# A change to a kernel

A Trainium2 kernel in raw Bass. Each change is traced through the code before it is run; then its result is given, and at the end why.

## The inputs

From the reference program:

~~~python
D_MODEL = 1024
BATCH = 1
SEQ = 256
DEPTH = 2
MEM_LEN = 256
MLA_HEADS = 8
MLA_NOPE = 64
MLA_ROPE = 32
MLA_V = 64
Q_LORA = 384
KV_LORA = 256
ROPE_THETA = 10000.0
Q_BLOCK = 128
HG_HEADS = 4
HG_KDIM = 128
HG_VDIM = 128
HG_CHUNK = 64
MEM_HEADS = 4
MEM_HDIM = 128
D_FF = 2816
N_BRANCH = 3
NORM_EPS = 1e-6
MLA_QK = MLA_NOPE + MLA_ROPE
HG_K = HG_HEADS * HG_KDIM
HG_V = HG_HEADS * HG_VDIM
MEM_W = MEM_HEADS * MEM_HDIM
IN_SPLITS = (Q_LORA, KV_LORA, MLA_ROPE, HG_K, HG_K, HG_V, HG_V, MEM_W, N_BRANCH * D_MODEL)
D_IN = sum(IN_SPLITS)
HEAD_DIM = 64
NSA_HEADS = 8
NSA_GROUPS = 2
CMP_BLOCK = 32
CMP_STRIDE = 16
CMP_HIDDEN = 256
SEL_BLOCK = 64
SEL_TOPK = 8
NSA_WINDOW = 512
SWA_HEADS = 8
SWA_GROUPS = 2
SWA_WINDOW = 128
FOX_HEADS = 8
FOX_GATE_BIAS = 3.0
REL_BUCKETS = 32
REL_MAX_DIST = 128
LN_EPS = 1e-5
DN_ALPHA = (2 * DEPTH) ** 0.25
DN_BETA = (8 * DEPTH) ** -0.25
W_A = NSA_HEADS * HEAD_DIM
KV_A = NSA_GROUPS * HEAD_DIM
W_B = SWA_HEADS * HEAD_DIM
def setup_inputs(seed=0):
    out = dict(first_inputs(seed))
    for name, value in second_inputs(seed + 1).items():
        if name != "x":
            out[name + "_2"] = value
    return out
def setup_inputs(seed=0):
    import zlib
    import numpy as np
    out = dict(_drawn_inputs(seed))
    spreads = {}
    factors = {'ffn1_norm': 4.455,
     'mix_norm': 3.771,
     'q_lat_norm': 8.0,
     'kv_lat_norm': 8.0,
     'hg_out_norm': 6.675,
     'mem_norm': 8.0,
     'ffn2_norm': 4.956,
     'final_norm': 2.764,
     'cmp_pe_k_2': 8.0,
     'cmp_pe_v_2': 7.47,
     'cmp_k_w1_2': 3.446,
     'cmp_k_w2_2': 3.462,
     'swa_sinks_2': 8.0,
     'fox_b_f_2': 64.0,
     'b_gate_2': 64.0}
    for name, (base, spread) in spreads.items():
        noise = np.random.default_rng([zlib.crc32(name.encode()), seed]).standard_normal(out[name].shape)
        drawn = base * np.exp(spread * noise) if base else spread * noise
        out[name] = __import__('jax').numpy.asarray(drawn.astype(out[name].dtype))
    for name, factor in factors.items():
        out[name] = (out[name] * factor).astype(out[name].dtype)
    return out
~~~

## The kernel

This version passes the check below. Parts that the changes do not touch are left out, as marked.

~~~python
from contextlib import ExitStack, contextmanager
import numpy as np
import concourse.bass as bass
from concourse import mybir
F32 = mybir.dt.float32
F32R = mybir.dt.float32r
I32 = mybir.dt.int32
ALU = mybir.AluOpType
ACT = mybir.ActivationFunctionType
AX = mybir.AxisListType.X
ALL = slice(None)
P = 128
S = 256
TT = S // P
D = 1024
KD = D // P
DEPTH = 2
F = 2816
FT = F // P
NEG = -1.0e30
LOW = -1.0e29
PIECE = 1024
R = 6
PIECES = (218, 213)
LAYERS = 2 * DEPTH
ALL_PIECES = DEPTH * sum(PIECES)
FFN_PIECES = 3 * FT
_FFN = [PIECE] * FFN_PIECES
WIDTHS = [_FFN + [PIECE] * 8 + [704] * 8 + [PIECE] * 24 + [0] * 6 + [PIECE] * 40 + _FFN,
          _FFN + [PIECE] * 17 + [832] * 4 + [PIECE] * 8 + [0, 0, PIECE, PIECE] * 4 + [PIECE] * 36 + _FFN]
MERGED = 20
FILL1 = {("level", i): [4 + i] for i in range(8)} | {
    ("ho", 0): [12, 13], ("mla", "start"): [14, 15, 16, 17], ("mla", 0): [18], ("mla", 1): [19], ("mla", 2): [20],
    ("mla", 3): [21], ("mem", 0): [22], ("mem", 1): [23]}
FILL2 = {("sc", 0): [8, 9]} | {(("slc", "win", "swa", "fox")[n // 4], n % 4): [10 + n] for n in range(14)}
assert sum(FILL1.values(), []) == list(range(4, 24)) and sum(FILL2.values(), []) == list(range(8, 24))
assert all(len(w) == n for w, n in zip(WIDTHS, PIECES))
NC_COLS = 128 + 256 + 256 + 16 + 32 + 8
NP_COLS = 512
SB_END = 229344
GROUP = 4
HIDDEN = 6
BRANCHES = (("mla", "hg", "mem"), ("nsa", "swa", "fox"))
STEPS1 = [("mla", hb, qt) for hb in range(2) for qt in range(TT)] + [("mem", 0, qt) for qt in range(TT)]
STEPS2 = [(name, hb, qt) for name in ("slc", "win", "swa", "fox") for hb in range(2) for qt in range(TT)]
TAIL = 3
# ... lines 47 to 52 stand in the diff
        self.count, self.labels = 0, {}
    def up(self, label=None, by=1):
        self.count += by
        if label is not None:
            k = named(self.places, label)
            assert k not in self.labels, (self.name, label)
            self.labels[k] = self.count
        return self.sem, by
    def value(self, v):
        return self.sem, v
    def after(self, label):
        old = self.book.get(self.name)
        return (self.sem, 1) if old is None else (self.sem, old[1][named(self.places, label)])
def named(places, label):
    return label if isinstance(label, tuple) and label[0] in ("piece", "norm", "y") else (places["layer"], label)
class Signals(dict):
    def __init__(self, nc, ctx, book, places):
        super().__init__()
        self.nc, self.ctx, self.book, self.places = nc, ctx, book, places
    def __missing__(self, name):
        sem = self.ctx.enter_context(self.nc.semaphore("s_" + name.replace(" ", "_")))
        self[name] = Signal(name, sem, self.book, self.places)
        return self[name]
    def counts(self):
        return {n: (s.count, s.labels) for n, s in self.items()}
def build(nc, a, new):
    dry = new()
    emit(nc, a, emit(dry, declare(dry), {}))
INPUTS = {
    "x": ((S, D), F32), "mem": ((S, D), F32), "pos": ((1, S), I32),
    "weights": ((ALL_PIECES, P, PIECE), F32), "params": ((2 * DEPTH, P, NP_COLS), F32),
    "rows": ((1 + 6 * DEPTH, 2, D), F32), "consts": ((P, NC_COLS), F32), "masks": ((P, 7 * P), I32),
    "onehots": ((32, 512), F32), "relb": ((32, 16), F32), "relmask": ((16, 512), F32),
}
def declare(nc):
    a = {n: nc.dram_tensor("in_" + n, s, t, kind="ExternalInput").ap() for n, (s, t) in INPUTS.items()}
    a["out"] = nc.dram_tensor("out_x", (S, D), F32, kind="ExternalOutput").ap()
    return a
def emit(nc, a, book):
    places = {"layer": 0}
    nc.disable_value_cache = True
    rel_dram = nc.dram_tensor("rel_by_distance", (COPIES, SPREAD), F32).ap()
    mem_dram = nc.dram_tensor("memory_transposed", (P, KD * S), F32).ap()
    with ExitStack() as ctx:
        sig = Signals(nc, ctx, book, places)
        def sb(name, shape, dt=F32):
            return ctx.enter_context(nc.sbuf_tensor(name, shape, dt))
        psA = ctx.enter_context(nc.psum_tensor("psA", [P, 2, 512], F32))
        psY = ctx.enter_context(nc.psum_tensor("psY", [P, 4, 512], F32))
        psT = ctx.enter_context(nc.psum_tensor("psT", [P, 2, 512], F32))
        BANK = {f"A{i}": psA[:, i, :] for i in range(2)}
# ... lines 104 to 117 stand in the diff
        hT = tuple(nc.alloc_sbuf_tensor_at(n, [P, HIDDEN, S], F32R, offset=steps + 4 * i * HIDDEN * S)
                   for i, n in enumerate(("hT_upper", "hT_rest")))
        ring = nc.alloc_sbuf_tensor_at("ring", [P, R, PIECE], F32, offset=slots)
        rest = nc.alloc_sbuf_tensor_at("rest", [P, R, PIECE], F32R, offset=slots)
        OT = nc.alloc_sbuf_tensor_at("OT", [P, 6, 4, S], F32, offset=overlay)
        turned_parts = (nc.alloc_sbuf_tensor_at("OT_upper", [P, 3, 4, S], F32R, offset=overlay),
                        nc.alloc_sbuf_tensor_at("OT_rest", [P, 3, 4, S], F32R, offset=overlay + 4 * 3 * 4 * S))
        par = sb("par", [P, NP_COLS])
        third = sb("Sc_third", [P, 4, S])
        sil = sb("sil", [P, 2, S])
        cst = sb("cst", [P, NC_COLS])
        st = sb("st", [P, 148])
        ident, CM, ones = cst[:, 0:128], cst[:, 128:384], cst[:, 384:640]
        invf, sgn, half = cst[:, 640:641], cst[:, 641:642], cst[:, 642:650]
        quarters, own_block = cst[:, 656:688], cst[:, 688:696]
        lnr = G[:, 0:8, :].rearrange("p a b -> p (a b)").rearrange("p (a b) -> p a b", a=2)
        xf = xn[:, :, :].rearrange("p a b -> p (a b)")
        memTg = OT[:, 0:2, :, :].rearrange("p a b c -> p (a b) c")
        memory_parts = (nc.alloc_sbuf_tensor_at("memory_upper", [P, KD, S], F32R, offset=overlay + 4 * KD * S),
                        nc.alloc_sbuf_tensor_at("memory_rest", [P, KD, S], F32R, offset=overlay))
        cn = xf[:, 0:1280].rearrange("p (t n) -> p t n", t=2)
        rotary = xf[:, 1280:1792].rearrange("p (t n) -> p t n", t=2)
        ARENA = 15132
        arena = sb("arena", [P, ARENA])
        used = [0]
        def take(*shape):
            n = int(np.prod(shape))
            v = arena[:, used[0]:used[0] + n]
            used[0] += n
            assert used[0] <= ARENA, used[0]
            if len(shape) == 2:
                v = v.rearrange("p (a b) -> p a b", a=shape[0])
            if len(shape) == 3:
                v = v.rearrange("p (a b c) -> p a b c", a=shape[0], b=shape[1])
            return v
        KT = take(8, S)
        QT = take(8, S)
        QM = take(4, S)
        KM = take(4, S)
        QH, KH, GC = (OT[:, i, :, :] for i in range(3))
        Am = take(2, 4, P)
        Aoff = take(4, P)
# ... lines 160 to 178 left out
        mergedB = take(KD, S)
# ... lines 180 to 204 left out
        def spread(ap, shape):
            return ap.broadcast_to(shape)
# ... lines 207 to 253 left out
        def ffn_base(f):
            return (0, after_mix())[f]
        def up_pieces(j):
            return 2 * GROUP if j == GROUP else 14 + 3 * (j - 5) if j < FT - 2 else 59 + 2 * (j - FT + 2)
        def loaded(h):
            return sig[f"place {h % R} loaded"].sem, 16 * (h // R + 1)
        def gates(place):
            return (FILL2 if second() else FILL1).get(place, [])
        def gate_piece(n):
            if second():
                return 97 + 4 * (n // 2) + n % 2 if n < 8 else 111 + n - 8
            return 102 + n if n < 4 else 112 + n - 4
        def width(h):
            first = DEPTH * PIECES[0]
            return WIDTHS[0][h % PIECES[0]] if h < first else WIDTHS[1][(h - first) % PIECES[1]]
        def split_upto(state, h, split):
            while state["split"] < min(base() + h + 1, ALL_PIECES):
                if width(state["split"]):
                    split(state["split"])
                state["split"] += 1
        assert nc.sbuf_base <= steps
        block = ctx.enter_context(nc.Block())
        @block.tensor
        def _(pe):
            state = {"piece": 0, "free": [], "A": 0}
            def mm(out, lhsT, rhs, start, stop, up=None):
                i = pe.matmul(out, lhsT, rhs, start=start, stop=stop)
                if up is not None:
                    i.then_inc(*up)
                elif state["free"]:
                    h = state["free"].pop(0)
                    i.then_inc(sig[f"place {h % R} emptied"].sem, 1)
            def piece():
                h = state["piece"]
                state["piece"] += 1
                if width(h):
                    pe.wait_ge(*sig["upper parts"].after(("piece", h)))
                    return upper[:, h % R, :], rest[:, h % R, :]
                pe.wait_ge(*loaded(h))
                return (ring[:, h % R, :],)
            def passes():
                yield 0, 0, True, False
                yield 0, 1, False, False
# ... lines 297 to 308 stand in the diff
                return tuple(p[index] for p in parts)
            def shaped(parts, n, pattern, **kw):
                return tuple(p[:, 0:n].rearrange(pattern, **kw) for p in parts)
            def next_a():
                state["A"] ^= 1
                return f"A{state['A'] ^ 1}"
            def turn(bank, label, tiles, src_ready=None):
                if src_ready is not None:
                    pe.wait_ge(*src_ready)
                out = fill(pe, bank, label)
                at_col = 0
                for n, t in enumerate(tiles):
                    i = pe.transpose(out[0:t.shape[1], at_col:at_col + P], t, ident)
                    at_col += P
                    if n == len(tiles) - 1:
                        i.then_inc(*filled(label))
                    elif state["free"]:
                        i.then_inc(sig[f"place {state['free'].pop(0) % R} emptied"].sem, 1)
            def turn_half(norm, tt):
                src = x if norm >= 3 * DEPTH else xn
                for h in range(2):
                    turn(f"T{h}", ("norm", norm, tt, h), [src[:, tt, (4 * h + q) * P:(4 * h + q + 1) * P] for q in range(4)],
                         scaled(norm, tt, h))
            def wait_half(norm, tt):
                for h in range(2):
                    pe.wait_ge(*taken(("norm", norm, tt, h)))
            def by_halves(label, norm, banks):
                turn_half(norm, 0)
                out = fill(pe, banks[0], label + (0,))
                parts = []
                for i in range(4):
                    if i < 3:
                        pe.wait_ge(*sig["residual's upper parts"].after(("norm", norm, 0, ("first", 0, 1)[i])))
                    h = state["piece"]
                    parts.append((h, shaped(piece(), PIECE, "p (k c) -> p k c", k=2)))
                    for q in range(2):
                        mm(out, xT[0][:, 2 * i + q, 0:P], parts[i][1][0][:, q], (i, q) == (0, 0), False)
                wait_half(norm, 0)
                for i in range(4):
                    for q in range(2):
                        mm(out, xT[1][:, 2 * i + q, 0:P], parts[i][1][0][:, q], False, False)
                for i in range(4):
                    pe.wait_ge(*sig["rest parts"].after(("piece", parts[i][0])))
                    for q in range(2):
                        mm(out, xT[0][:, 2 * i + q, 0:P], parts[i][1][1][:, q], False, (i, q) == (3, 1),
# ... lines 354 to 356 left out
                for i in range(4):
                    if i < 3:
                        pe.wait_ge(*sig["residual's upper parts"].after(("norm", norm, 1, ("first", 0, 1)[i])))
                    for w, v in ((0, 0), (1, 0), (0, 1)):
                        if (w, v) == (0, 1) and i % 2 == 0:
                            pe.wait_ge(*taken(("norm", norm, 1, i // 2)))
                        for q in range(2):
                            last = (i, v, q) == (3, 1, 1)
                            mm(out, xT[v][:, 2 * i + q, P:S], parts[i][1][w][:, q], (i, w, v, q) == (0, 0, 0, 0), last,
                               filled(label + (1,)) if last else None)
                    state["free"].append(parts[i][0])
            def tail(label, ys, lhs, ready):
                parts = []
                for t in range(TT):
                    for i in range(TAIL):
                        if t == 0:
                            h = state["piece"]
                            parts.append((h, piece()))
                            pe.wait_ge(*ready(i))
                        h, s = parts[i]
                        end = i == TAIL - 1
                        order = [(n, w, v) for n in range(2) for w, v in ((0, 0), (0, 1), (1, 0))]
                        for n, w, v in order if end else sorted(order, key=lambda o: o[1]):
                            if (t, n, w) == (0, 0, 1):
                                pe.wait_ge(*sig["rest parts"].after(("piece", h)))
                            last = end and w == 1
                            mm(ys[2 * t + n], lhs(v, i, t), s[w][:, n * 512:(n + 1) * 512], False, last,
                               filled(label + (2 * t + n,)) if last else None)
                        if t == 1:
                            state["free"].append(h)
            def features(label, n_tiles, rhs, kt, w):
                for n in range(0, n_tiles, 2):
                    lab = (label, n // 2)
                    out = fill(pe, next_a(), lab)
                    for j in range(2):
                        for k in range(kt):
                            mm(out[:, j * S:(j + 1) * S], w(n + j, k), rhs(k), k == 0, k == kt - 1,
                               filled(lab) if j == 1 and k == kt - 1 else None)
            def by_features(label, banks, rhs=None, into=None):
                rhs = xT if rhs is None else rhs
                for n in range(banks):
                    lab = (label, n)
                    out = fill(pe, into[n] if into else next_a(), lab)
                    for j in range(2):
                        s = shaped(piece(), PIECE, "p (k c) -> p k c", k=KD)
# ... lines 402 to 404 left out
            def gate(pieces):
                for n in pieces:
                    lab, j = ("gate", n // 2), n % 2
                    if j == 0:
                        state["gate bank"] = fill(pe, f"Y{2 + n // 2 % 2}", lab)
                    assert state["piece"] == base() + gate_piece(n)
                    s = shaped(piece(), PIECE, "p (k c) -> p k c", k=KD)
                    by_parts(state["gate bank"][:, j * S:(j + 1) * S], s, filled(lab) if j == 1 else None)
                    free()
            def by_tokens(label, width, lhs=None, between={}, banks=None):
                lhs = xT if lhs is None else lhs
                banks = banks or [next_a(), next_a()]
                outs = [fill(pe, banks[t], (label, t)) for t in range(TT)]
                for h in range(4):
                    if h in between:
                        between[h]()
                    s = shaped(piece(), 2 * width, "p (k c) -> p k c", k=2)
                    for w, v, first, last in passes():
                        for t in range(TT):
                            for q in range(2):
                                k = 2 * h + q
                                mm(outs[t][:, 0:width], lhs[v][:, k, t * P:(t + 1) * P], s[w][:, q, 0:width], first and k == 0,
                                   last and k == KD - 1, filled((label, t)) if last and k == KD - 1 else None)
                    free()
            def ffn(f, norm, also={}):
                by_halves(("ag", f), norm, ["A0", "A1"])
                outs = [fill(pe, f"Y{t}", ("bg", f, t)) for t in range(TT)]
                for i in range(4):
                    s = shaped(piece(), PIECE, "p (k c) -> p k c", k=2)
                    for w, v, first, last in passes():
                        for t in range(TT):
                            for q in range(2):
                                mm(outs[t], xT[v][:, 2 * i + q, t * P:(t + 1) * P], s[w][:, q], first and (i, q) == (0, 0),
                                   last and (i, q) == (3, 1), filled(("bg", f, t)) if last and (i, q) == (3, 1) else None)
                    free()
                def turn_group():
                    for t in range(TT):
                        turn(f"T{t}", ("hg", f, t), [O[:, t, j * P:(j + 1) * P] for j in range(GROUP)], taken(("bg", f, t)))
                def up(j, between=None):
                    lab = ("ab", f, j)
                    out = fill(pe, f"A{j % 2}", lab)
                    for v in range(2):
                        s = shaped(piece(), PIECE, "p (k c) -> p k c", k=KD)
                        by_parts(out[:, v * S:(v + 1) * S], s, filled(lab) if v == 1 else None)
                        free()
                        if v == 0 and between is not None:
                            between()
                y = ("y", norm + 1)
                ys = []
                def ready(j):
                    if j < GROUP:
                        return taken(("hg", f, 1))
                    return taken(("ab", f, j))
                def down(j):
                    s = piece()
                    pe.wait_ge(*ready(j))
                    if j == 0:
                        pe.wait_ge(*taken(("hg", f, 0)))
# ... lines 463 to 471 stand in the diff
                    down(j)
                for j in range(GROUP + 1, FT):
                    up(j)
                    if j < FT - TAIL + 1:
                        down(j - 1)
                    if j in also:
                        also[j]()
                tail(y, ys, lambda v, i, t: hT[v][:, (FT - TAIL + i) % HIDDEN, t * P:(t + 1) * P],
                     lambda i: ready(FT - TAIL + i))
                state["A"] = 0
            def attention(q, k, v, extra, before, between, opening):
                todo = steps_here()
                def scores(n):
                    name, hb, qt = todo[n]
                    if n in before:
                        before[n]()
                    w = key_tiles(name, qt) * P
                    labs = [("s", name, hb, qt, b) for b in range(2)]
                    if not second():
                        for b, lab in enumerate(labs):
                            out = fill(pe, f"A{b}", lab)
                            for j in range(2):
                                h = 4 * hb + 2 * b + j
                                mm(out[:, j * S:j * S + w], q[name](h, qt), k[name](h, w), True, True,
                                   filled(lab) if j == 1 else None)
                        return
                    outs = [fill(pe, f"A{b}", lab) for b, lab in enumerate(labs)]
                    for j in range(2):
                        products = [[(q[name](4 * hb + 2 * j + b, qt), k[name](4 * hb + 2 * j + b, w))] +
                                    (extra[name](4 * hb + 2 * j + b, qt, w) if name in extra else []) for b in range(2)]
                        for i in range(len(products[0])):
                            end = i == len(products[0]) - 1
                            for b in range(2):
                                mm(outs[b][:, j * S:j * S + w], *products[b][i], i == 0, end, filled(labs[b]) if end and j else None)
                def turn_by_halves(n):
                    name, hb, qt = todo[n]
                    pe.wait_ge(*sig["weights"].after((name, hb, qt)))
                    labs = [("pt", name, hb, qt, r) for r in range(2)]
                    outs = [fill(pe, f"T{r}", lab) for r, lab in enumerate(labs)]
                    tiles = [(kt, j) for kt in range(key_tiles(name, qt)) for j in range(4)]
                    for i, (kt, j) in enumerate(tiles):
                        for r in range(2):
                            half = slice(64 * r, 64 * r + 64)
# ... lines 515 to 517 left out
                            elif state["free"]:
                                t.then_inc(sig[f"place {state['free'].pop(0) % R} emptied"].sem, 1)
                def rest(n):
# ... lines 521 to 536 left out
                    for j in range(4):
                        for kt in range(key_tiles(name, qt)):
                            end = kt == key_tiles(name, qt) - 1
                            for side in sides:
                                mm(out[side, j * dv:(j + 1) * dv], PT[:, n % 2, kt, j, side], v[name](4 * hb + j, kt), kt == 0, end,
                                   filled(lab) if j == 3 and end and side is sides[-1] else None)
                opening(scores)
                for n in range(len(todo)):
                    if n + 2 < len(todo):
                        scores(n + 2)
                    rest(n)
# ... lines 548 to 550 left out
            def branch_product(i):
# ... lines 552 to 555 left out
                s = shaped(piece(), PIECE, "p (k c) -> p k c", k=4)
                lab = ("wo", br, n)
                out = fill(pe, ("A0", "A1", "Y2")[i] if i < 3 else next_a(), lab)
                for j in range(2):
                    for w, v, first, last in passes():
                        for k in range(4):
                            mm(out[:, j * S:(j + 1) * S], s[w][:, k, j * P:(j + 1) * P], turned_parts[v][:, br, k],
                               first and k == 0, last and k == 3, filled(lab) if last and j == 1 and k == 3 else None)
                free()
            def merge(norm, made=1):
                last = BRANCHES[second()][2]
                for i in range(made, 12):
                    if i == 2:
                        turn_o(last, lambda qt: taken(("o", last, 0 if last == "mem" else 1, qt)))
                    branch_product(i)
                y = ("y", norm)
                ys = [fill(pe, f"Y{b}", y + (b,)) for b in range(4)]
                for k in range(KD - TAIL):
                    if k % 2 == 0:
                        pe.wait_ge(*sig["merged parts"].after(k // 2))
                    s = piece()
                    for w, v, first, last in passes():
                        for b in range(4):
                            mm(ys[b], xT[v][:, k, (b // 2) * P:(b // 2 + 1) * P],
                               s[w][:, (b % 2) * 512:(b % 2 + 1) * 512], first and k == 0, False)
                    free()
                tail(y, ys, lambda v, i, t: xT[v][:, KD - TAIL + i, t * P:(t + 1) * P],
                     lambda i: sig["merged parts"].after((KD - TAIL + i) // 2))
# ... lines 584 to 587 left out
            def relative():
                pe.wait_ge(*sig["rel tables"].value(16 * 3))
                mm(fill(pe, "T0", "rel")[0:16, :], relb, onehot, True, True, filled("rel"))
            def block1(l):
# ... lines 592 to 595 left out
                pe.wait_ge(*sig["memory rest"].after(0))
# ... lines 597 to 602 left out
                for k in range(KD):
                    s = piece()
                    for w, v, first, last in passes():
                        for t in range(TT):
                            lhsT = xT[v][:, k, t * P:(t + 1) * P]
                            mm(outs[t][:, 0:384], lhsT, s[w][:, 0:384], first and k == 0, last and k == KD - 1,
                               filled(("c", t)) if last and k == KD - 1 else None)
                            mm(outs[2 + t][:, 0:320], lhsT, s[w][:, 384:704], first and k == 0, last and k == KD - 1,
                               filled(("c", 2 + t)) if last and k == KD - 1 else None)
# ... lines 612 to 632 left out
                s, = shaped(piece(), PIECE, "p (k c) -> p k c", k=2)
                features("uk", 4, lambda k: cT[:, 3 + k, :], 2, lambda n, k: s[:, k, n * P:(n + 1) * P])
                free()
                s, = shaped(piece(), PIECE, "p (k c) -> p k c", k=2)
                for t in range(TT):
                    out = fill(pe, next_a(), ("uv", t))
                    for k in range(2):
                        mm(out, cT[:, 3 + k, t * P:(t + 1) * P], s[:, k, :], k == 0, k == 1,
# ... lines 641 to 645 left out
                for t in range(TT):
                    lab = ("diag", t)
                    out = fill(pe, next_a(), lab)
                    for h in range(4):
                        for z in range(0, P, 32):
                            c = slice(t * P + z, t * P + z + 32)
                            mm(out[z:z + 32, h * P + z:h * P + z + 32], KH[:, h, c], QH[:, h, c], True, True,
                               filled(lab) if h == 3 and z == 96 else None)
                for i in range(8):
# ... lines 655 to 657 left out
                    if i < 7:
                        for t in range(TT):
                            lab = ("level", i, t)
                            out = fill(pe, next_a(), lab)
                            for h in range(4):
                                c = tl[:, h, t * P:(t + 1) * P]
                                o = out[:, h * P:(h + 1) * P]
                                if i == 6:
                                    mm(o[0:64, 64:P], c[:, 0:64], c[:, 64:P], True, True, filled(lab) if h == 3 else None)
                                    continue
                                w = 32 if i < 5 else 64
                                for z in range(0, P, w):
                                    mm(o[z:z + w, z:z + w], c[:, z:z + w], c[:, z:z + w], True, True,
                                       filled(lab) if z + w == P and h == 3 else None)
                    else:
                        lab = ("level", i, 0)
                        out = fill(pe, next_a(), lab)
                        for h in range(4):
                            mm(out[:, h * P:(h + 1) * P], tl[:, h, 0:P], tl[:, h, P:S], True, True,
                               filled(lab) if h == 3 else None)
                if state["A"]:
                    state["A"] = 0
# ... lines 680 to 683 left out
                for t in range(TT):
                    lab = ("ho", t)
                    out = fill(pe, f"Y{t}", lab)
                    for h in range(4):
                        o = out[:, h * P:(h + 1) * P]
                        v = lambda s: VH[:, s, h * P:(h + 1) * P]
                        last = filled(lab) if h == 3 else None
                        if t == 0:
                            mm(o, Am[:, 0, h, :], v(0), True, True, last)
                        else:
                            mm(o, Aoff[:, h, :], v(0), True, False)
                            mm(o, Am[:, 1, h, :], v(1), False, True, last)
# ... lines 696 to 724 left out
            def block2(l):
# ... lines 726 to 734 left out
                s = shaped(piece(), PIECE, "p (k c) -> p k c", k=KD)
# ... lines 736 to 741 left out
                def quarter_sums(z, between=None):
# ... lines 743 to 745 left out
                    for q in range(4):
                        s, = shaped(piece(), PIECE, "p (l c) -> p l c", l=4)
                        for c in range(4):
                            mm(out[32 * c:32 * c + 32, 0:S], ZB[:, 4 * q + c, :], s[:, c, :], q == 0, q == 3,
                               filled(lab) if q == 3 and c == 3 else None)
                        free()
                        if q % 2:
                            first = 4 * (z == "v") + q - 1
                            gate([first])
                            if q == 1 and between is not None:
                                between()
                            gate([first + 1])
# ... lines 758 to 760 left out
                    adding = quarters if z == "k" else quarters.unsqueeze(1).broadcast_to([P, 4, 32])
                    w = 32 if z == "k" else P
                    for m in range(2):
                        mm(out[:, w * m:w * m + w], ZS[:, z == "v", m * P:(m + 1) * P], adding, True, True,
                           filled(lab) if m == 1 else None)
                def compressed_keys():
                    pe.wait_ge(*taken(("cmp", "k")))
                    out = fill(pe, "Y1", ("cmp out", "k"))
                    for m in range(2):
                        mm(out[:, 0:32], par[:, 56 + m * P:56 + (m + 1) * P], HC[:, m, :], m == 0, m == 1,
# ... lines 771 to 773 left out
                state["A"] = 0
                for n in (("qa", 0), ("qa", 1), ("cmp out", "k"), ("cmp sums", "k"), ("cmp sums", "v")):
                    pe.wait_ge(*taken(n))
                for qt in range(TT):
# ... lines 778 to 780 left out
                    for i in range(4):
                        mm(out[:, i * 32:(i + 1) * 32], QA[:, i, qt * P:(qt + 1) * P], both, True, True,
# ... lines 783 to 785 left out
                for m in range(2):
                    mm(out[:, 0:64], HV[:, m, :], par[:, 312 + m * 64:312 + (m + 1) * 64],
# ... lines 788 to 794 left out
                def compressed_out(qt):
# ... lines 796 to 799 left out
                    mm(out, PT[:, qt, 0, 0, :], flatten(VC), True, True, filled(lab))
# ... lines 801 to 814 left out
                attention({"slc": qa, "win": qa, "swa": lambda h, qt: QB[side(h), h // 2, qt * P:(qt + 1) * P],
# ... lines 816 to 820 left out
                          {"fox": lambda h, qt, w: [(CF[side(h), 0, qt * P:(qt + 1) * P], chosen(h).broadcast_to([64, w])),
                                                    (chosen(h).broadcast_to([64, P]), CF[side(h), 1, 0:w])]},
# ... lines 823 to 833 left out
        def _(sp):
# ... lines 835 to 838 left out
            rounds = ALL_PIECES // R
            for r in range(R):
# ... lines 841 to 843 left out
            with sp.Fori(1, rounds) as go:
                for r in range(R):
                    sp.wait_ge(sig[f"place {r} emptied"].sem, go)
                    load(r, go * R + r)
            for r in range(ALL_PIECES % R):
                sp.wait_ge(sig[f"place {r} emptied"].sem, rounds)
                load(r, rounds * R + r)
# ... lines 851 to 857 left out
        def _(pool):
# ... lines 859 to 874 left out
            state = {"split": 0}
            def split(h):
                pool.wait_ge(*sig["upper parts"].after(("piece", h)))
                r, n = h % R, width(h)
                pool.tensor_tensor(rest[:, r, 0:n], ring[:, r, 0:n], upper[:, r, 0:n], ALU.subtract)\
                    .then_inc(*sig["rest parts"].up(("piece", h)))
            def upto(h):
                split_upto(state, h, split)
            def until(h):
                upto(h + 3)
            def norm_powers(norm, first):
                for tt in range(TT):
# ... lines 887 to 890 left out
                    if tt == 0:
                        upto(first + 3)
# ... lines 893 to 896 left out
            def block1(l):
# ... lines 898 to 933 left out
                else:
# ... lines 935 to 939 left out
                    pool.dma_start(bass.AP(rel_dram.tensor, rel_dram.offset, [[512, 16], [SPREAD, COPIES], [1, 512]]),
                                   relsum.unsqueeze(1).broadcast_to([16, COPIES, 512])).then_inc(sig["rel stored"].sem, 16)
# ... lines 942 to 994 left out
        def _(dve):
# ... lines 996 to 1001 left out
            def variance(label, parts):
                for n, (src, dst, count) in enumerate(parts):
# ... lines 1004 to 1006 left out
            def rests(norm, tt):
                for h in range(2):
                    lab = ("norm", norm, tt, h)
                    dve.wait_ge(*sig["residual's upper parts"].after(lab))
                    v = (ALL, slice(4 * h, 4 * h + 4), slice(tt * P, (tt + 1) * P))
                    tt_(xT[1][v], at(lab).rearrange("p (q c) -> p q c", q=4), xT[0][v], ALU.subtract)\
# ... lines 1013 to 1081 left out
            def hidden(f, also={}):
# ... lines 1083 to 1087 left out
                for t in range(TT):
                    lab = ("hg", f, t)
                    dve.wait_ge(*sig["hidden upper parts"].after((f, t)))
                    v = (ALL, slice(0, GROUP), slice(t * P, (t + 1) * P))
                    tt_(hT[1][v], at(lab).rearrange("p (q c) -> p q c", q=GROUP), hT[0][v], ALU.subtract)\
                        .then_inc(*read(lab))
                for j in range(GROUP, FT):
# ... lines 1095 to 1098 left out
                    link(dve.tensor_copy(hT[0][:, j % HIDDEN, :], v))
                    tt_(hT[1][:, j % HIDDEN, :], v, hT[0][:, j % HIDDEN, :], ALU.subtract).then_inc(*read(lab))
                    if j in also:
                        also[j]()
            def soften(n, scale, bias, sink):
# ... lines 1104 to 1106 left out
                for b in range(2):
# ... lines 1108 to 1111 left out
                    if bias is None:
# ... lines 1113 to 1118 left out
                if sink is None:
# ... lines 1120 to 1127 left out
            def weigh(n, dv, sink, gate, first):
# ... lines 1129 to 1133 left out
                if sink is not None:
                    link(tt_(sums, sums, sunk(n), ALU.add))
                link(dve.reciprocal(r, sums))
                if gate is not None:
# ... lines 1138 to 1142 left out
                rb = r.unsqueeze(2).broadcast_to([P, 4, dv])
                if first:
# ... lines 1145 to 1159 left out
            def turned(name, br, gain=None):
                for qt in range(TT):
                    lab = ("ot", name, qt)
                    dve.wait_ge(*sig["turned upper parts"].after((name, qt)))
                    src, v = at(lab).rearrange("p (q c) -> p q c", q=4), (ALL, br, ALL, slice(qt * P, (qt + 1) * P))
                    if gain is None:
# ... lines 1166 to 1169 left out
            def merge():
                def rest_of(n):
                    dve.wait_ge(*sig["merged upper parts"].after(n))
                    v = slice(2 * n, 2 * n + 2)
                    tt_(xT[1][:, v, :], sums_of(n), xT[0][:, v, :], ALU.subtract).then_inc(*sig["merged parts"].up(n))
                added = {}
                for n, br in MERGE:
# ... lines 1177 to 1180 left out
                    if br == 0:
                        dve.wait_ge(*(taken(("ot", BRANCHES[second()][2], n)) if n < 2 else sig["merged parts"].after(n - 2)))
# ... lines 1183 to 1201 left out
            causal_bias = lambda hb, b, c, w: CM[:, c:c + w].unsqueeze(1).broadcast_to([P, 2, w])
# ... lines 1203 to 1245 left out
            def memory_gained(l):
# ... lines 1247 to 1254 left out
                tt_(memTg, src, par[:, 24:32].unsqueeze(2).broadcast_to([P, KD, S]), ALU.mult)\
                    .then_inc(*sig["memory scaled"].up(0))
            def memory_rest(h):
                dve.wait_ge(*sig["memory upper"].after(0))
                v = slice(4 * h, 4 * h + 4)
                tt_(memory_parts[1][:, v, :], memTg[:, v, :], memory_parts[0][:, v, :], ALU.subtract)\
                    .then_inc(*sig["memory rest"].up(0) if h else sig["vector step"].up())
# ... lines 1262 to 1293 left out
            def block1(l):
# ... lines 1295 to 1310 left out
                for t in range(TT):
                    lab = ("c", 2 + t)
                    dve.wait_ge(*full(lab))
                    dve.tensor_copy(rotary[:, t, :].rearrange("p (z d c) -> p z d c", z=2, d=4),
                                    at(lab)[:, 256:320].rearrange("p (z c) -> p z c", z=2).unsqueeze(2)
                                    .broadcast_to([P, 2, 4, 32])).then_inc(*sig["rotary copied"].up(t))
# ... lines 1317 to 1327 left out
                for i in range(2):
                    r = slice(64 * (1 - i), 64 * (1 - i) + 64)
                    j = tt_(KT[r, i:8:2, :], sil[r, 0:1, :].broadcast_to([64, 4, S]), sil[r, 1:2, :].broadcast_to([64, 4, S]), ALU.add)
# ... lines 1331 to 1338 left out
                wide = lambda v: v.unsqueeze(2).broadcast_to([P, 4, S])
# ... lines 1340 to 1342 left out
                for t in range(TT):
                    for h, (lo, n) in enumerate(((0, 3), (3, 2))):
                        lab = ("cT", t, h)
                        dve.wait_ge(*full(lab))
                        tt_(cT[:, lo:lo + n, t * P:(t + 1) * P], at(lab)[:, 0:n * P].rearrange("p (q c) -> p q c", q=n),
                            par[:, 32 + lo:32 + lo + n].unsqueeze(2).broadcast_to([P, n, P]), ALU.mult)\
# ... lines 1349 to 1375 left out
                def gaps(i):
# ... lines 1377 to 1382 left out
                    mid = halves(GP, i)[0][:, :, (1 << i) - 1:1 << i].broadcast_to(list(g0.shape))
# ... lines 1384 to 1393 left out
                def chosen(i):
                    for t in range(2 if i < 7 else 1):
# ... lines 1396 to 1398 left out
                        if i < 7:
# ... lines 1400 to 1402 left out
                            dve.copy_predicated(Am[:, t], MASK[:, i:i + 1, :].broadcast_to([P, 4, P]), src)\
# ... lines 1404 to 1412 left out
                for t in range(TT):
# ... lines 1414 to 1416 left out
                    dve.copy_predicated(Am[:, t], ident.bitcast(I32).unsqueeze(1).broadcast_to([P, 4, P]),
# ... lines 1418 to 1450 left out
            def compressed_table():
                dve.wait_ge(sig["bias"].sem, 16 * (P // COPIES))
                own()
                for qt, (c, first) in enumerate(((7, 159), (15, 31))):
                    t = BIAS[:, 0:8, first:first + 16 * (c - 1) + 1]
# ... lines 1456 to 1458 left out
            def block2(l):
# ... lines 1460 to 1491 left out
                def blocks_of(z, pe_cols):
                    for g in range(2):
                        zz = Z2[:, g, :]
                        src = bass.AP(zz.tensor, zz.offset, [zz.ap[0], (2, 16), (16, 15)])
                        i = tt_(ZB[:, :, 16 * g:16 * g + 15], src, pe_cols.unsqueeze(2).broadcast_to([P, 16, 15]), ALU.add)
# ... lines 1497 to 1528 left out
                for qt in range(TT):
# ... lines 1530 to 1538 left out
                    tt_(sc, sc, m.unsqueeze(2).broadcast_to([P, 8, 16]), ALU.subtract)\
# ... lines 1540 to 1542 left out
                tt_(VC, at(lab)[:, 0:64].unsqueeze(1).broadcast_to([P, 8, 64]), own_block.unsqueeze(2).broadcast_to([P, 8, 64]),
# ... lines 1544 to 1552 left out
                def compressed_out(qt):
# ... lines 1554 to 1556 left out
                    tt_(O[:, qt, :].rearrange("p (h c) -> p h c", h=8), at(lab).rearrange("p (h c) -> p h c", h=8),
                        r.unsqueeze(2).broadcast_to([P, 8, 64]), ALU.mult).then_inc(*read(lab))
# ... lines 1559 to 1586 left out
        def _(act):
# ... lines 1588 to 1593 left out
            def squares(label, src, junk, tt, ready):
                for h in range(2):
                    c = slice(512 * h, 512 * h + 512)
                    if ready is not None:
# ... lines 1598 to 1601 left out
            def merged_uppers():
                first = after_mix() - MERGED
                for n in range(4):
                    upto(first + 3 * n + 6)
                    act.wait_ge(*sig["merged"].after(n))
                    go(xT[0][:, 2 * n:2 * n + 2, :], sums_of(n), ACT.Copy, sig["merged upper parts"].up(n))
# ... lines 1608 to 1619 left out
            state = {"split": 0}
            def split(h):
                act.wait_ge(*loaded(h))
                r, n = h % R, width(h)
                go(upper[:, r, 0:n], ring[:, r, 0:n], ACT.Copy, sig["upper parts"].up(("piece", h)))
            def upto(h):
                split_upto(state, h, split)
            def until(h):
                upto(h + 3)
            def uppers(norm, tt):
                for h in range(2):
                    lab = ("norm", norm, tt, h)
                    act.wait_ge(*full(lab))
                    for q, n in ((0, 2), (2, 2)) if h == 0 else ((0, 4),):
                        go(xT[0][:, 4 * h + q:4 * h + q + n, tt * P:(tt + 1) * P],
                           at(lab)[:, q * P:(q + n) * P].rearrange("p (q c) -> p q c", q=n),
                           ACT.Copy, sig["residual's upper parts"].up(lab if q + n == 4 else ("norm", norm, tt, "first")))
            def prepare(norm, first):
                upto(first + 1)
                norm_squares(norm, 0)
                upto(first + 2)
                uppers(norm, 0)
                upto(first + 3)
                norm_squares(norm, 1)
                uppers(norm, 1)
            def hidden(f, also={}):
# ... lines 1646 to 1652 left out
                for t in range(TT):
                    lab = ("hg", f, t)
                    act.wait_ge(*full(lab))
                    go(hT[0][:, 0:GROUP, t * P:(t + 1) * P], at(lab).rearrange("p (q c) -> p q c", q=GROUP), ACT.Copy,
                       sig["hidden upper parts"].up((f, t)))
                for j in range(GROUP, FT):
# ... lines 1659 to 1663 left out
                    if j >= GROUP + 2:
                        act.wait_ge(*taken(("ab", f, j - 2)))
                    go(sil[:, j % 2, :], at(lab)[:, 0:S], ACT.Silu, sig["silu"].up((f, j)))
            def copy(lab, out, n=None, func=ACT.Copy, piece=None, **kw):
                if piece is not None:
# ... lines 1669 to 1719 left out
            def turned(name, br, **kw):
                for qt in range(TT):
                    lab = ("ot", name, qt)
                    act.wait_ge(*full(lab))
                    go(turned_parts[0][:, br, :, qt * P:(qt + 1) * P], at(lab).rearrange("p (q c) -> p q c", q=4),
                       ACT.Copy, sig["turned upper parts"].up((name, qt)), **kw)
# ... lines 1726 to 1845 left out
            def block2(l):
# ... lines 1847 to 1858 left out
                for t in range(TT):
                    until(86)
                    act.wait_ge(*full(("vt", t)))
                    go(FT8[:, t, :].rearrange("p (a b) -> p a b", b=8)[:, 0:9:8, :],
                       at(("vt", t))[:, 408:416].unsqueeze(1).broadcast_to([P, 2, 8]), ACT.Copy, sig["forget logits"].up(t))
# ... lines 1864 to 1919 left out
def tiles(w, cols=None):
    w = w if cols is None else w[:, cols]
# ... lines 1922 to 1924 left out
def stream(i):
    out = np.zeros((ALL_PIECES, P, PIECE), np.float32)
    at = [0]
    def put(*parts):
        c = 0
        for v in parts:
# ... lines 1931 to 1942 left out
    def ffn(w1, w2):
# ... lines 1944 to 1947 left out
        for first in (0, F):
            by_rows(w1[:, first:first + GROUP * P], 2)
        up(GROUP)
        for j in range(GROUP):
            put(t2[:, j])
        for j in range(GROUP + 1, FT):
# ... lines 1954 to 1958 left out
    for l in range(DEPTH):
# ... lines 1960 to 1964 left out
        cuts = np.cumsum([0, 384, 256, 32, 512, 512, 512, 512, 512, 3072])
        lat, kr, hq, hf, hi, hg, mq, gate = (w[:, p:q] for p, q in zip(
            [0, *cuts[2:9]], [cuts[2], *cuts[3:]]))
# ... lines 1968 to 1987 left out
    for l in range(DEPTH):
        ffn(i["ffn1_w1_2"][l], i["ffn1_w2_2"][l])
        w = i["w_in_2"][l]
        cuts = np.cumsum([0, 512] + [128] * 6 + [24, 512, 128, 128, 512, 512, 512, 8])
        (qa, kc, vc, ks, vs, kw, vw, ga, qb, kb, vb, qc, kx, vx, f) = (w[:, p:q] for p, q in zip(cuts, cuts[1:]))
# ... lines 1993 to 2083 left out
~~~

## The check

Each version is built for the chip and then run in the instruction-level simulator with its race detector on. The run must end, and the outputs must be finite and agree with the reference within bounds. A version can fail by a data race, a semaphore race, a deadlock, NaN or inf, wrong values, a read of memory that it has not written, or a refusal by the build. The simulator fills memory that was never written with NaN and refuses most reads of bytes that still belong to an earlier tile. The race detector takes semaphore waits and drains, with what follows from them, as order. Queue order serves between TensorE's matmuls and transposes, except in the row-tile case below; on another engine it does not order a compute instruction's write after an earlier compute instruction's read, whatever the distance. It also counts as data races, when nothing orders them, two engines on one PSUM bank and 32-partition quadrant, reads included; two matmuls from different row tiles of one tiling mode into one bank and quadrant; and two Pool instructions in which different Q7 cores both read or both write the same 16 partitions, the cores being counted from each operand's start partition. A wait on an engine's compute instruction covers its earlier compute instructions. Most reads of SBUF or PSUM bytes last written under another tensor's name are refused, padding included.

## Change 1, to the kernel above

~~~diff
--- before.py
+++ after.py
@@ -47,6 +47,8 @@
 MERGE = [(0, 0), (0, 1), (1, 0), (0, 2), (1, 1), (1, 2)] + [(n, br) for n in range(2, 4) for br in range(3)]
 SPREAD = 16 * 512 + 8
 COPIES = 16
+WHOLE = ((0, 512), (512, 1024))
+BEFORE_UP = ((0, 512), (512, 784), (784, 1024))
 class Signal:
     def __init__(self, name, sem, book, places):
         self.name, self.sem, self.book, self.places = name, sem, book, places
@@ -104,14 +106,16 @@
         BANK |= {f"Y{i}": psY[:, i, :] for i in range(4)}
         BANK |= {f"T{i}": psT[:, i, :] for i in range(2)}
         bank_of = {}
+        sb("before_upper", [P, 40])
         upper = sb("upper", [P, R, PIECE], F32R)
         x = sb("x", [P, TT, D])
         xn = sb("xn", [P, TT, D])
+        sb("before_turned", [P, 48])
         xT = (sb("xT_upper", [P, KD, S], F32R), sb("xT_rest", [P, KD, S], F32R))
         G = sb("G", [P, 24, S])
         O = sb("O", [P, TT, 512])
         overlay = SB_END - 4 * 6 * 4 * S
-        slots = overlay - 4 * R * PIECE
+        slots = overlay - 192 - 4 * R * PIECE
         steps = slots - 4 * 16 * S
         Sc = nc.alloc_sbuf_tensor_at("Sc", [P, 2, 4, S], F32, offset=steps)
         PT = nc.alloc_sbuf_tensor_at("PT", [P, 2, 2, 4, P], F32, offset=steps + 4 * 8 * S)
@@ -297,12 +301,10 @@
                 pe.wait_ge(*sig["rest parts"].after(("piece", state["piece"] - 1)))
                 yield 1, 0, False, True
             def by_parts(out, s, up, rhs=xT):
-                for k in range(KD):
-                    for b_ in range(2):
-                        mm(out, s[0][:, k], rhs[b_][:, k], (k, b_) == (0, 0), False)
-                pe.wait_ge(*sig["rest parts"].after(("piece", state["piece"] - 1)))
-                for k in range(KD):
-                    mm(out, s[1][:, k], rhs[0][:, k], False, k == KD - 1, up if k == KD - 1 else None)
+                for a_, b_, first, last in passes():
+                    for k in range(KD):
+                        mm(out, s[a_][:, k], rhs[b_][:, k], first and k == 0, last and k == KD - 1,
+                           up if last and k == KD - 1 else None)
             def free():
                 state["free"].append(state["piece"] - 1)
             def cut(parts, *index):
@@ -463,9 +465,11 @@
                         ys.extend(fill(pe, f"Y{b}", y + (b,)) for b in range(4))
                     for w, v, first, last in passes():
                         for t in range(TT):
-                            for n in range(2):
-                                mm(ys[2 * t + n], hT[v][:, j % HIDDEN, t * P:(t + 1) * P], s[w][:, n * 512:(n + 1) * 512],
-                                   first and j == 0, False)
+                            cuts = BEFORE_UP if j >= GROUP - 1 and last and t == TT - 1 else WHOLE
+                            for c0, c1 in cuts:
+                                n = c0 // 512
+                                mm(ys[2 * t + n][:, c0 - n * 512:c1 - n * 512], hT[v][:, j % HIDDEN, t * P:(t + 1) * P],
+                                   s[w][:, c0:c1], first and j == 0, False)
                     free()
                 up(GROUP, turn_group)
                 for j in range(GROUP):
~~~

### Trace

1. The diff, hunk by hunk.
 - New constants `WHOLE` and `BEFORE_UP`, which are column cuts of a 1024-wide output.
 - New tensor `before_upper` [128, 40] fp32 in front of `upper`; new tensor `before_turned` [128, 48] fp32 between `xn` and `xT`; `slots` is lowered by 192 bytes, and `steps` with it.
 - `by_parts` issues its 24 matmuls through `passes()`, in the order (0,0), (0,1), (1,0), instead of interleaving the first two by `k`. It touches the A and Y banks of its callers and the waits on "rest parts".
 - `down(j)` in `ffn` splits the last matmul of the last pass, for `t == 1` and `j >= 3`, into columns 512:784 and 784:1024 of the 1024-wide output, both in the Y3 bank.

2. Fixed addresses. `overlay` = 229344 - 24576 = 204768. `slots` was 204768 - 24576 = 180192 and is now 180000. `steps` was 163808 and is now 163616. `ring` and `rest` both cover 180000 to 204576, and `OT` starts at 204768, so 192 bytes lie idle between them. `Sc` covers 163616 to 171808 and `PT` 171808 to 180000. The two `hT` tensors take 2 x 6144 = 12288 bytes from `steps`, ending at 175904. `OT_upper`, `OT_rest`, `memory_upper` and `memory_rest` hang on `overlay`, which has not moved. The overlaps between names are therefore exactly the earlier ones. 163616 and 180000 are multiples of 32, hence of the 4-byte element size.

3. Does `assert nc.sbuf_base <= steps` still hold? The printed tensors in bytes per partition: `upper` 24576, `x` 8192, `xn` 8192, `xT` 16384, `G` 24576, `O` 4096, `par` 2048, `third` 4096, `sil` 2048, `cst` 696 x 4 = 2784, `st` 592, `arena` 60528. They sum to 158112. The new tensors add 160 + 192 = 352, giving 158464 against 163616, with whatever is reserved in front of them not counted. Before, it was 158112 against 163808. The change uses 544 bytes of the room. Lines 160 to 178 and 180 to 204 are left out and may allocate more through `sb`, so the exact total cannot be formed. The printed lines show no overflow.

4. Do the new tensors disturb a view? `xf` flattens only `xn`: `cn` takes columns 0:1280 and `rotary` 1280:1792 of its 2048. `lnr` lies inside `G`, and `memTg` inside `OT`. No printed view runs from `xn` into `xT` or from a neighbour into `upper`. The two fillers are never read, so their unwritten bytes reach no instruction. Both sizes, 160 and 192 bytes, are multiples of 32 and keep later starts aligned.

5. `by_parts`, traced. `passes()` yields (0, 0, True, False), then (0, 1, False, False), then waits on "rest parts" for `state["piece"] - 1`, then yields (1, 0, False, True).
 - First trip: `k` = 0..7 of `s[0]` x `rhs[0]`, with start true only at `k == 0`.
 - Middle trip: `s[0]` x `rhs[1]`, no start and no stop.
 - Last trip: `s[1]` x `rhs[0]`, stop and `up` only at `k == 7`.
 The same 24 products are made, with one start and one stop. The sum is taken in another order, which alters only fp32 rounding.

6. Is the wait in `passes()` placed before every read of `s[1]`? The generator resumes after the second yield only when the loop asks for the third triple, so the wait is issued after 16 matmuls and before the seventeenth. The old code waited at the same point. The callers `up` and `gate` call `piece()` directly before `by_parts`, so `state["piece"] - 1` names the right piece.

7. Could the read of `rhs[1]` now come too early? It used to be the second matmul and is now the ninth. Whatever ordering stood before `by_parts` still stands, and the read has only moved later. No wait was removed.

8. Does the slot release change? `mm` pops one entry of `state["free"]` on a matmul without `up`. The first matmul of `by_parts` has no `up` in either version, so a pending piece is released at the same place. The releasing matmul follows all readers of the freed piece, and the Trainium skill's TensorE page says that matmuls start and complete in program order. The number of increments per place is unchanged, so the `Fori` loads see the same counts.

9. Two groups in one bank: `up(j)` fills `out[:, 0:256]` and then `out[:, 256:512]`. The second start clears the bits of the whole bank, but the first group has already had its last matmul, since `by_parts` for `v == 0` is issued entirely first. `gate` follows the same pattern with `j`. The new order stays within a single call.

10. `down(j)`, traced. For j = 0, 1, 2 the cuts are always `WHOLE`: n = 0, 1 and columns 0:512 of each bank, as before. For j = 3 with passes one and two, or with t = 0, `WHOLE` again. For j = 3, third pass, t = 1: (0,512) gives n = 0, ys[2] columns 0:512; (512,784) gives n = 1, ys[3] columns 0:272 with `s[1][:, 512:784]`; (784,1024) gives n = 1, ys[3] columns 272:512 with `s[1][:, 784:1024]`. Widths 272 and 240 sum to 512 and match on both sides. A middle j = 10 and the last j = 18 (from `j < FT - TAIL + 1` = 20) run alike.

11. Do the split pieces accumulate properly? Start is `first and j == 0`; with `last` true, `first` is False. The bits of all 512 columns of Y3 were set by the full-width matmuls at j = 0. Per the Trainium skill's PSUM page, a matmul without the first flag adds where the bit is set, element by element, so both parts add. Each stays in one bank and spans 128 partitions. The operands are still F32R in SBUF, with 4-byte aligned starts and at most 512 columns.

12. Does the extra matmul upset releases? It has no `up`, and one more chance to pop `state["free"]` adds no increment, as `free()` for this piece comes after the loops. Any older entry was popped by an earlier matmul in the same call. `tail` then closes each Y bank at full width after the remaining pieces, and its label and `filled` increments are untouched.

13. Weighing. No wait, increment or bank assignment has moved, and each product is still made once. The riskiest new access is the partial write to Y3 columns 272:512 without start, closed by `first and j == 0` at j = 0 over the full bank. What remains open is the space assertion with 544 bytes less room. The forecast is that the version passes.

Verdict before the run: it passes the check (chance of passing: 92 in 100).

### Result

The version passed the check. It also gave the right result on a Trainium2 chip.

## Why change 1 passed

A near version was refused by the build:

~~~text
AssertionError: Matmult output 0 (psA): the access pattern [[1024, 128], [0, 2], [1, 256]] ([step, count] pairs, steps in elements) names some elements more than once. No semaphore wait can go between two writes of one instruction, and bass does not define which of them stays (an accumulating DMA loses additions). Name each element once, or split the instruction into several, each waiting for the one before to complete.
  line 478, in ffn: up(GROUP, turn_group)
  line 456, in up: by_parts(out[:, v * S:(v + 1) * S], s, filled(lab) if v == 1 else None)
  line 306, in by_parts: mm(twice, s[0][:, k], xT_both[:, :, k, :], k == 0, False)
[cut]
~~~

From that version to this one (the hunks that bear on the fault; 2 others are left out):

~~~diff
--- before.py
+++ after.py
@@ -105,15 +107,14 @@
         BANK |= {f"T{i}": psT[:, i, :] for i in range(2)}
         bank_of = {}
-        sb("before_upper", [P, 24])
+        sb("before_upper", [P, 40])
         upper = sb("upper", [P, R, PIECE], F32R)
         x = sb("x", [P, TT, D])
         xn = sb("xn", [P, TT, D])
-        sb("before_turned", [P, 8])
-        xT_both = sb("xT", [P, 2, KD, S], F32R)
-        xT = (xT_both[:, 0], xT_both[:, 1])
+        sb("before_turned", [P, 48])
+        xT = (sb("xT_upper", [P, KD, S], F32R), sb("xT_rest", [P, KD, S], F32R))
         G = sb("G", [P, 24, S])
         O = sb("O", [P, TT, 512])
         overlay = SB_END - 4 * 6 * 4 * S
-        slots = overlay - 4 * R * PIECE
+        slots = overlay - 192 - 4 * R * PIECE
         steps = slots - 4 * 16 * S
         Sc = nc.alloc_sbuf_tensor_at("Sc", [P, 2, 4, S], F32, offset=steps)
@@ -301,15 +302,8 @@
                 yield 1, 0, False, True
             def by_parts(out, s, up, rhs=xT):
-                if rhs is xT:
-                    twice = out.unsqueeze(1).broadcast_to([P, 2, S])
+                for a_, b_, first, last in passes():
                     for k in range(KD):
-                        mm(twice, s[0][:, k], xT_both[:, :, k, :], k == 0, False)
-                else:
-                    for b_ in range(2):
-                        for k in range(KD):
-                            mm(out, s[0][:, k], rhs[b_][:, k], (k, b_) == (0, 0), False)
-                pe.wait_ge(*sig["rest parts"].after(("piece", state["piece"] - 1)))
-                for k in range(KD):
-                    mm(out, s[1][:, k], rhs[0][:, k], False, k == KD - 1, up if k == KD - 1 else None)
+                        mm(out, s[a_][:, k], rhs[b_][:, k], first and k == 0, last and k == KD - 1,
+                           up if last and k == KD - 1 else None)
             def free():
                 state["free"].append(state["piece"] - 1)
~~~

The fragile place is the upper-part products in `by_parts`. `s[0]` must meet both `rhs[0]` and `rhs[1]`, and both products must add into the same 256 columns.

The near version did this in one instruction: `twice = out.unsqueeze(1).broadcast_to([P, 2, S])` with `xT_both[:, :, k, :]`. Its output pattern [[1024, 128], [0, 2], [1, 256]] has a step of 0 with count 2, so each element is named twice. The build refused it at `up(GROUP, turn_group)`. The deciding rule comes from that message: name each element once, or split the instruction.

Here `for a_, b_, first, last in passes():` issues `mm(out, s[a_][:, k], rhs[b_][:, k], ...)`, one product per instruction, each naming its output once. Start is true only for the first of 24 matmuls. Later ones add, by the Trainium skill's PSUM page. The third pass waits on "rest parts" inside `passes()`.

The split in `down` is safe for the same reason. Columns 0:272 and 272:512 of the Y3 bank are disjoint and carry no start, and the full width was written at `j == 0`.

The simulator run passed, and the chip gave the right result.

The trace in hindsight. The forecast was right. Step 5 decided it, with 24 single products, one start and one stop; steps 6, 10 and 11 closed the wait and the column split. Recounted: the printed tensors sum to 158112, or 158464 with the fillers, and 544 bytes of the room were used. Step 7 followed only the `rhs[1]` reads. The `rhs[0]` reads moved earlier (`k == 7` from the fifteenth matmul to the eighth), but no wait stood between them. Step 3 rested on left-out lines for its total; the build settles `assert nc.sbuf_base <= steps`. Step 6 checked only `up` and `gate`; other callers may stand in left-out lines, and the passing run leaves no fault there in the simulator.

To carry over. When matmuls of an accumulation are merged, reordered or split by columns, check that each instruction's output pattern names every element once, that start stays on the first full-width write only, and that the wait for a late operand still precedes its first read.
